# A change to a kernel

A Trainium2 kernel in raw Bass. Each change is traced through the code before it is run; then its result is given, and at the end why.

## The inputs

From the reference program:

~~~python
D_MODEL = 1024
BATCH = 1
SEQ = 256
DEPTH = 1
RNN_WIDTH = 1024
RNN_BLOCKS = 16
RNN_BLOCK_DIM = RNN_WIDTH // RNN_BLOCKS
CONV_WIDTH = 4
LRU_C = 8.0
N_HEADS = 8
HEAD_DIM = 128
ATTN_WIDTH = N_HEADS * HEAD_DIM
ROPE_DIM = HEAD_DIM // 4
ROPE_THETA = 500000.0
MOBA_BLOCK = 256
MOBA_TOPK = 3
Q_CHUNK = 256
N_EXPERTS = 32
TOP_K = 4
D_EXPERT = 1024
SWIGLU_LIMIT = 7.0
SWIGLU_ALPHA = 1.702
EXPERT_ROWS = 256
EPS = 1e-6
NEG = -1e30
kernel_name = 'hybrid_rglru_moba_moe'
_drawn_inputs = setup_inputs
def setup_inputs(seed: int = 0) -> dict:
    key = jax.random.key(seed)
    ks = jax.random.split(key, 21)
    f32 = jnp.float32
    def nrm(k, shape, scale):
        return jax.random.normal(k, shape, f32) * scale
    in_cols = 2 * RNN_WIDTH + 3 * ATTN_WIDTH + 2 * D_MODEL
    u = jax.random.uniform(ks[9], (DEPTH, RNN_WIDTH), f32, minval=0.9, maxval=0.999)
    s_lam = u ** (1.0 / LRU_C)
    return {
        'x': nrm(ks[0], (BATCH, SEQ, D_MODEL), 1.0),
        'norm_mix_g': 1.0 + nrm(ks[1], (DEPTH, D_MODEL), 0.02),
        'w_in': nrm(ks[2], (DEPTH, D_MODEL, in_cols), D_MODEL ** -0.5),
        'conv_w': nrm(ks[3], (DEPTH, CONV_WIDTH, RNN_WIDTH), CONV_WIDTH ** -0.5),
        'conv_b': nrm(ks[4], (DEPTH, RNN_WIDTH), 0.01),
        'lru_wx': nrm(ks[5], (DEPTH, RNN_BLOCKS, RNN_BLOCK_DIM, RNN_BLOCK_DIM), RNN_BLOCK_DIM ** -0.5),
        'lru_bx': nrm(ks[6], (DEPTH, RNN_WIDTH), 0.01),
        'lru_wa': nrm(ks[7], (DEPTH, RNN_BLOCKS, RNN_BLOCK_DIM, RNN_BLOCK_DIM), RNN_BLOCK_DIM ** -0.5),
        'lru_ba': nrm(ks[8], (DEPTH, RNN_WIDTH), 0.01),
        'lru_a_param': jnp.log(s_lam) - jnp.log1p(-s_lam),
        'w_proj_rnn': nrm(ks[10], (DEPTH, RNN_WIDTH, D_MODEL), RNN_WIDTH ** -0.5),
        'w_proj_attn': nrm(ks[11], (DEPTH, ATTN_WIDTH, D_MODEL), ATTN_WIDTH ** -0.5),
        'w_out': nrm(ks[12], (DEPTH, D_MODEL, D_MODEL), D_MODEL ** -0.5),
        'norm_ffn_g': 1.0 + nrm(ks[13], (DEPTH, D_MODEL), 0.02),
        'router_w': nrm(ks[14], (DEPTH, D_MODEL, N_EXPERTS), D_MODEL ** -0.5),
        'router_b': nrm(ks[15], (DEPTH, N_EXPERTS), 0.01),
        'expert_w_gu': nrm(ks[16], (DEPTH, N_EXPERTS, D_MODEL, 2 * D_EXPERT), D_MODEL ** -0.5),
        'expert_b_gu': nrm(ks[17], (DEPTH, N_EXPERTS, 2 * D_EXPERT), 0.01),
        'expert_w_down': nrm(ks[18], (DEPTH, N_EXPERTS, D_EXPERT, D_MODEL), D_EXPERT ** -0.5),
        'expert_b_down': nrm(ks[19], (DEPTH, N_EXPERTS, D_MODEL), 0.01),
        'norm_final_g': 1.0 + nrm(ks[20], (D_MODEL,), 0.02),
    }
def setup_inputs(seed=0):
    import zlib
    import numpy as np
    out = dict(_drawn_inputs(seed))
    spreads = {}
    factors = {'lru_bx': 21.683,
     'lru_ba': 34.255,
     'expert_b_gu': 8.0,
     'expert_b_down': 8.0,
     'norm_final_g': 8.727,
     'router_b': 2.706}
    for name, (base, spread) in spreads.items():
        noise = np.random.default_rng([zlib.crc32(name.encode()), seed]).standard_normal(out[name].shape)
        drawn = base * np.exp(spread * noise) if base else spread * noise
        out[name] = __import__('jax').numpy.asarray(drawn.astype(out[name].dtype))
    for name, factor in factors.items():
        out[name] = (out[name] * factor).astype(out[name].dtype)
    return out
~~~

## The kernel

This version passes the check below. Parts that the changes do not touch are left out, as marked.

~~~python
from contextlib import ExitStack
import numpy as np
import concourse.bass as bass
from concourse import mybir
D = 1024
T = 256
P = 128
KT = D // P
TT = T // P
H = 8
N_E = 32
TOP_K = 4
SLOTS = 64
PASSES = T // SLOTS
PER_PASS = N_E + 1
HALF = D // 2
EPS = 1e-6
NEG = -1e30
ROPE = 32
# ... lines 20 to 26 left out
RING = 6
# ... lines 28 to 31 left out
V_GMIX, V_CONVW, V_CONVB, V_BX, V_BA, V_AP, V_GFFN, V_GROW, N_VEC = 0, 1, 5, 6, 7, 8, 9, 10, 11
GU_RUN = 4
DN_RUN = 4
def program(nc, x, vecs, rope, w_in, lru_wx, lru_wa, w_proj_rnn, w_proj_attn, w_out,
# ... lines 36 to 41 left out
    with ctx:
        def sb(name, shape, dt=f32):
            return ctx.enter_context(nc.sbuf_tensor(name, shape, dt))
        def sem(name):
            return ctx.enter_context(nc.semaphore(name))
# ... lines 47 to 80 left out
        dn = [at(f"dn{r}", kb, [P, DN_RUN, D]) for r, kb in enumerate((64, 80, 203))]
        gfin = at("gfin", 160, [P, D])
        actT = at("actT", 164, [P, 4, P])
        y_sb = at("y_sb", 166, [P, 512])
        g1, l1, act_s = (at(n, 168 + 2 * i, [P, 512]) for i, n in enumerate(("g1", "l1", "act_s")))
        wT = [at(f"wT{i}", 174 + i, [P, T]) for i in range(2)]
# ... lines 87 to 91 left out
        actT_last, y_last = at("actT_last", 176, [P, 4, P]), at("y_last", 170, [P, 512])
        y_hold = at("y_hold", 168, [P, 4, HALF])
        squares = at("squares", 184, [P, TT, D], bf16)
        fin = at("fin", 188, [P, TT, D])
        part = [at(f"part{i}", 184 + 4 * i, [P, TT, D], bf16) for i in range(3)]
        b4 = at("b4", 196, [P, HALF])
        bdn4, gT4 = at("bdn4", 200, [P, HALF]), at("gT4", 202, [P, T])
# ... lines 99 to 108 left out
        rbb = sb("rbb", [P, N_E])
        ident = sb("ident", [P, P])
        tri = sb("tri", [P, P], bf16)
        ones = sb("ones", [P, P], bf16)
        iota = sb("iota", [P, SLOTS])
        ident4 = sb("ident4", [P, N_E + 1])
# ... lines 115 to 121 stand in the diff
        cmax = stat[0:1, 26:27]
        spare = stat[:, 27:28]
        eps = stat[:, 28:29]
        cneg, cpos = stat[:, 32:40], stat[:, 40:48]
        spu = stat[:, 48:56]
        sp2 = stat[:, 56:64]
        ss2p = stat[:, 64:68].rearrange("p (t n) -> p t n", t=TT)
        cnt_i = sb("cnt_i", [1, 1], i32)
        ps = ctx.enter_context(nc.psum_tensor("ps", [P, 8, 512], f32))
# ... lines 131 to 136 left out
        x_landed = [sem(f"x_landed{t}") for t in range(TT)]
        gathered_part, xg_part = sem("gathered_part"), sem("xg_part")
        first_landed, spare_ready = [sem(f"first_landed{i}") for i in range(2)], sem("spare_ready")
        w_landed = [sem(f"w_landed{i}") for i in range(LAND)]
        hi_ready, lo_ready, filled, evicted = sem("hi_ready"), sem("lo_ready"), sem("filled"), sem("evicted")
        gu_landed = [[sem(f"gu_landed{p}_{m}") for m in range(2)] for p in range(2)]
        early_landed = [[sem(f"early_landed{p}_{m}") for m in range(4)] for p in range(2)]
        dn_landed = [sem(f"dn_landed{r}") for r in range(3)]
        (vec_landed, rope_landed, wx_landed, wa_landed, b4_landed, rw_landed, rbb_landed,
         bdn_landed, gfin_landed, out_landed) = (sem(n + "_landed") for n in (
             "vec", "rope", "wx", "wa", "b4", "rw", "rbb", "bdn", "gfin", "out"))
        rot_landed = [sem("rotq_landed"), sem("rotk_landed")]
        consts_ready, bd_zeroed, pool_step = sem("consts_ready"), sem("bd_zeroed"), sem("pool_step")
        iota_ready, zrow_ready = sem("iota_ready"), sem("zrow_ready")
        bias_ready, dve_step = sem("bias_ready"), sem("dve_step")
        ss_ready, var_ready, sd_ready, xs_ready = (sem(n) for n in ("ss_ready", "var_ready", "sd_ready", "xs_ready"))
        xT_filled, xT_ready = sem("xT_filled"), sem("xT_ready")
        xT_hi = sem("xT_hi")
        absap_ready, expap_ready, cc_ready = sem("absap_ready"), sem("expap_ready"), sem("cc_ready")
        xc_ready, rope_done = sem("xc_ready"), sem("rope_done")
        gates_filled, gates_read, tanh_done, a_ready = (sem(n) for n in (
            "gates_filled", "gates_read", "tanh_done", "a_ready"))
        zsig_ready, sxc_ready, a2_ready, m2_ready, mult_ready, gelu_ready, hg_ready, hghi_ready, hglo_ready = (
            sem(n) for n in ("zsig_ready", "sxc_ready", "a2_ready", "m2_ready", "mult_ready", "gelu_ready",
                             "hg_ready", "hghi_ready", "hglo_ready"))
        s_filled, negmax_ready, p_exp, p_ready = (sem(n) for n in (
            "s_filled", "negmax_ready", "p_exp", "p_ready"))
        pT_filled, pT_ready, o_filled, ohi_ready, o_ready = (sem(n) for n in (
            "pT_filled", "pT_ready", "o_filled", "ohi_ready", "o_ready"))
        mixr_done, mixsum_ready, mixT_filled, mixhi_ready, mix_ready = (sem(n) for n in (
            "mixr_done", "mixsum_ready", "mixT_filled", "mixhi_ready", "mix_ready"))
        first_half = sem("first_half")
        x1_ready, ss2_ready, var2_ready, sd2_ready, rstd2_ready, hn_ready = (sem(n) for n in (
            "x1_ready", "ss2_ready", "var2_ready", "sd2_ready", "rstd2_ready", "hn_ready"))
        x1T_filled, x1T_ready, x1T_last, rw_scaled, sel0_ready = (sem(n) for n in (
            "x1T_filled", "x1T_ready", "x1T_last", "rw_scaled", "sel0_ready"))
        part0_ready, rest_ready, part1_ready, parts_ready = (sem(n) for n in (
            "part0_ready", "rest_ready", "part1_ready", "parts_ready"))
        lg_filled, negm_ready, ex_ready, mask_ready, pos_filled, pos_ready = (sem(n) for n in (
            "lg_filled", "negm_ready", "ex_ready", "mask_ready", "pos_filled", "pos_ready"))
        gates_ready, count_ready, gT_filled, gT_ready, y_opened = (sem(n) for n in (
            "gates_ready", "count_ready", "gT_filled", "gT_ready", "y_opened"))
        sel_ready, gathered, xg_ready = sem("sel_ready"), sem("gathered"), sem("xg_ready")
        gu_used, dn_used, gu_read = sem("gu_used"), sem("dn_used"), sem("gu_read")
        wT_filled, wT_ready, glu_ready, sig_ready, t_ready, act_ready = (sem(n) for n in (
            "wT_filled", "wT_ready", "glu_ready", "sig_ready", "t_ready", "act_ready"))
# ... lines 183 to 188 stand in the diff
        w_dn_rows = w_down.rearrange("l e k n -> (l e k) n")
        def most_rows(eng):
            eng.wait_ge(count_ready, 1)
            return eng.value_load(cnt_i[0:1, 0:1], min_val=0, max_val=T)
        def overflow_passes(eng, most, body):
# ... lines 194 to 210 left out
        def _(sp):
# ... lines 212 to 216 left out
            def load_early(e, m):
                par = e % 2
                src = w_gu_rows[e * D:(e + 1) * D, :].rearrange("(p k) n -> p k n", p=P)
                sp.dma_start(gu[par][m // 2][:, m % 2 * 2:m % 2 * 2 + 2, :], src[:, 2 * m:2 * m + 2, :]).then_inc(
                    early_landed[par][m], 16)
            def load_gu(row, par, wait):
                src = w_gu_rows[ds(row, D), :].rearrange("(p k) n -> p k n", p=P)
                for m in range(2):
                    wait(2 * m + 1)
                    sp.dma_start(gu[par][m][:, :, :], src[:, GU_RUN * m:GU_RUN * m + GU_RUN, :]).then_inc(
                        gu_landed[par][m], 16)
            def load_half(row, h, room):
                src = w_dn_rows[ds(row + h * HALF, HALF), :].rearrange("(p j) n -> p j n", p=P)
                sp.dma_start(dn[room][:, :, :], src).then_inc(dn_landed[room], 16)
            def load_dn(row, wait):
                for h in range(2):
                    wait(h)
                    load_half(row, h, h)
            def load_ring(j):
                sp.wait_ge(dn_used, j - 2)
                load_half(j // 2 * D, j % 2, j % 3)
            for u, src in enumerate(blocks):
                if u >= LAND:
                    sp.wait_ge(lo_ready, PIECES * (u - LAND + 1))
                src = src.rearrange("(k p) n -> p k n", p=P)
                if u == 0:
                    for i in range(2):
                        sp.dma_start(land[0][:, :, P * i:P * i + P], src[:, :, P * i:P * i + P]).then_inc(
                            first_landed[i], 16)
                    sp.dma_start(land[0][:, :, 256:512], src[:, :, 256:512]).then_inc(w_landed[0], 16)
                else:
                    sp.dma_start(land[u % LAND][:, :, :], src).then_inc(w_landed[u % LAND], 16)
                if u == 1:
                    for q in range(4):
                        sp.dma_start(b4[32 * q:32 * q + 32, :], b_gu[0, :, q * HALF:(q + 1) * HALF]).then_inc(
                            b4_landed, 16)
                    sp.wait_ge(bd_zeroed, 1)
                    for w, bd, landed in ((lru_wx, wx_bd, wx_landed), (lru_wa, wa_bd, wa_landed)):
                        for odd in range(2):
                            src = w[0].rearrange("(j o) i k -> o i j k", o=2)[odd]
                            sp.dma_start(bd[64 * odd:64 * odd + 64, :, 64 * odd:64 * odd + 64], src).then_inc(
# ... lines 258 to 262 left out
                if u == 17:
                    sp.wait_ge(filled, 29)
                    for q in range(4):
                        sp.dma_start(bdn4[32 * q:32 * q + 32, :], b_down[0, :, (q % 2) * HALF:(q % 2 + 1) * HALF]
                                     ).then_inc(bdn_landed, 16)
                if u == 4:
                    load_half(D, 0, 2)
                if u == 13:
                    sp.wait_ge(hg_ready, 1)
                    load_half(0, 1, 1)
# ... lines 273 to 279 left out
            load_half(0, 0, 0)
# ... lines 281 to 299 left out
            for e in range(4, RING):
# ... lines 301 to 303 left out
            load_gu(RING * D, 0, lambda m: sp.wait_ge(gu_used, 4 * RING + (m + 1 - 8)))
            load_ring(2 * RING - 1)
            load_gu(RING * D + D, 1, lambda m: sp.wait_ge(gu_used, 4 * RING + (m + 1 - 4)))
            load_dn(RING * D, lambda h: sp.wait_ge(dn_used, 2 * RING + (h + 1 - 2)))
            with sp.Fori(RING // 2 + 1, N_E // 2 - 1, 1) as i:
                load_gu(i * (2 * D), 0, lambda m: sp.wait_ge(gu_used, 4 * (2 * i) + (m + 1 - 8)))
                load_dn(i * (2 * D) - D, lambda h: sp.wait_ge(dn_used, 4 * i + (h + 1 - 4)))
                load_gu(i * (2 * D) + D, 1, lambda m: sp.wait_ge(gu_used, 4 * (2 * i) + (m + 1 - 4)))
                load_dn(i * (2 * D), lambda h: sp.wait_ge(dn_used, 4 * i + (h + 1 - 2)))
            E = N_E - 2
            load_gu(E * D, 0, lambda m: sp.wait_ge(gu_used, 4 * E + (m + 1 - 8)))
            load_dn((E - 1) * D, lambda h: sp.wait_ge(dn_used, 2 * E + (h + 1 - 4)))
# ... lines 316 to 322 stand in the diff
            for i, (h, a, b) in enumerate(LAST_ROWS):
                sp.wait_ge(gu_used, 4 * (N_E - 2) + 1 + h)
                sp.dma_start(dn_last[h][:, a:b, :], src[h][:, a:b, :]).then_inc(last_landed[i], 16)
            sp.wait_ge(dn_used, 2 * N_E)
            def again(p):
                with sp.Fori(0, N_E // 2, 1) as i:
                    E, row = p * N_E + 2 * i, i * (2 * D)
                    load_gu(row, 0, lambda m: sp.wait_ge(gu_used, 4 * E + (m + 1 - 8)))
                    load_dn(row, lambda h: sp.wait_ge(dn_used, 2 * E + (h + 1 - 2)))
                    load_gu(row + D, 1, lambda m: sp.wait_ge(gu_used, 4 * E + (m + 1 - 4)))
                    load_dn(row + D, lambda h: sp.wait_ge(dn_used, 2 * E + (h + 1)))
# ... lines 334 to 340 stand in the diff
        def _(pool):
            steps = [0]
            def link(ins):
                steps[0] += 1
                ins.then_inc(pool_step, 1)
                pool.wait_ge(pool_step, steps[0])
# ... lines 347 to 371 left out
        def _(pe):
            mm = nc.tensor.matmul
            def keep_clock(bank, n):
                for _ in range(n):
                    mm(ps[:, bank, :], ones[:, :], ones[:, :].unsqueeze(1).to_broadcast([P, 4, P]),
# ... lines 377 to 387 left out
            def transposed(h, bank, src_hi, src_lo, base=0, first=False):
                for c in range(2):
# ... lines 390 to 392 left out
                    for k in range(KT):
                        if first and c == 0:
                            pe.wait_ge(xT_ready, k + 1)
                        mm(to, w_hi[:, b, k, :], src_hi[:, k, :], start=k == 0, stop=False)
                        mm(to, w_hi[:, b, k, :], src_lo[:, k, :], start=False, stop=False)
                    pe.wait_ge(lo_ready, base + (2 * h + c + 1))
                    for k in range(KT):
                        last = mm(to, w_lo[:, b, k, :], src_hi[:, k, :], start=False, stop=k == KT - 1)
                last.then_inc(filled, 1)
            def by_rows_of(h, bank, src_hi, src_lo, mixing=False, between=None):
                for c in range(2):
# ... lines 404 to 410 left out
                    def times_hi(t, src):
                        rows = slice(t * P, (t + 1) * P)
                        for k in ks:
                            mm(ps[:, bank + t, :], src[:, k, rows], w_hi_rows[:, p, k % 2, :],
                               start=k == 0 and src is src_hi, stop=False)
                    def times_lo(t):
                        rows = slice(t * P, (t + 1) * P)
                        for k in ks:
                            last = mm(ps[:, bank + t, :], src_hi[:, k, rows], w_lo_rows[:, p, k % 2, :],
# ... lines 420 to 449 left out
            def lru_gates(j):
# ... lines 451 to 458 left out
                mm(ps[:, b, T:2 * T], wa_bd[:, j, :], xc[:, j, :], start=True, stop=True).then_inc(gates_filled, 1)
# ... lines 460 to 465 left out
            def scores(i):
# ... lines 467 to 473 left out
                mm(ps[:, 4 + i % 2, P:384], q[:, P:T], k, start=True, stop=True).then_inc(s_filled, 1)
# ... lines 475 to 482 left out
            def times_v(i):
# ... lines 484 to 492 left out
                mm(o[:, P:T], v1, pT[i % 2][:, T:384], start=False, stop=True).then_inc(o_filled, 1)
# ... lines 494 to 544 left out
            def logits(t, ks):
                for k in ks:
                    last = mm(ps[:, t, 0:N_E], x1T[:, k, t * P:(t + 1) * P], rw[:, k, :],
# ... lines 548 to 565 left out
            def open_y(t):
                for h in range(2):
                    last = mm(ps[:, 2 * t + h, :], ident[:, :], x_sb[:, t, h * HALF:(h + 1) * HALF],
                              start=True, stop=False)
                last.then_inc(y_opened, 1)
            def add_bias(par):
                for c in range(2):
                    for h in range(2):
                        rows = slice(32 * (2 * c + h), 32 * (2 * c + h) + 32)
                        mm(ps[64 * h:64 * h + 64, 4 + c, :], bsel[par][rows, :], b4[rows, :], start=True, stop=False)
# ... lines 576 to 583 left out
            mm(ps[:, 7, 0:N_E], tri[:, :], maskb[:, 0, :], start=True, stop=True)
            mm(ps[:, 7, N_E:2 * N_E], ones[:, :], maskb[:, 0, :], start=True, stop=False)
            mm(ps[:, 7, N_E:2 * N_E], tri[:, :], maskb[:, 1, :], start=False, stop=True)
            mm(ps[:, 7, 64:96], ones[:, :], maskb[:, 0, :], start=True, stop=False)
            mm(ps[:, 7, 64:96], ones[:, :], maskb[:, 1, :], start=False, stop=True).then_inc(pos_filled, 1)
            keep_clock(6, 3)
            def gather(buf, bank=6):
                for k in range(KT):
                    for n, (t, q) in enumerate((t, q) for t in range(TT) for q in range(3)):
                        last = mm(ps[:, bank, k * SLOTS:(k + 1) * SLOTS], part[q][:, t, k * P:(k + 1) * P],
                                  sel[buf][:, t, :], start=n == 0, stop=n == 3 * TT - 1)
                last.then_inc(gathered, 1)
            def gather_first(q):
# ... lines 597 to 600 left out
                for j in range(2):
                    for t in range(TT):
                        last = mm(ps[:, 6 + q % 2, j * SLOTS:(j + 1) * SLOTS], hn[:, t, (2 * q + j) * P:(2 * q + j + 1) * P],
# ... lines 604 to 609 left out
            def add_b_down():
                pe.wait_ge(gates_ready, 1)
                for t in range(TT):
                    last = nc.tensor.transpose(ps[:, 7, t * P:(t + 1) * P], gates4[:, t], ident[:, :])
                last.then_inc(gT_filled, 1)
                pe.wait_ge(gT_ready, 1)
                pe.wait_ge(bdn_landed, 64)
# ... lines 617 to 627 stand in the diff
                    pe.wait_ge(gu_read, E + (par + 1))
                    add_bias(par)
                for m in range(4):
                    if early:
                        pe.wait_ge(early_landed[par][m], 16 * early)
                    elif m % 2 == 0:
# ... lines 634 to 638 left out
                    for r in range(2):
                        k = 2 * m + r
                        for c in range(2):
                            for h in range(2):
                                last = mm(ps[64 * h:64 * h + 64, 4 + c, :], xg[:, k * SLOTS:(k + 1) * SLOTS],
                                          gu[par][m // 2][:, m % 2 * 2 + r, c * D + h * HALF:c * D + (h + 1) * HALF],
# ... lines 645 to 654 left out
                last.then_inc(wT_filled, 1)
            def turn_act(E, par):
                pe.wait_ge(act_ready, E + (par + 1))
                for j in range(4):
                    last = nc.tensor.transpose(ps[:, 7, j * P:(j + 1) * P], act_s[:, j * P:(j + 1) * P], ident[:, :])
# ... lines 660 to 665 stand in the diff
                pe.wait_ge(dn_landed[j % 3], 16 * (j // 3 + 1))
                return dn[j % 3]
            def down(half, room, bank=6, src=actT, js=range(DN_RUN)):
                for j in js:
                    for h in range(2):
                        last = mm(ps[64 * h:64 * h + 64, bank, :], src[:, j, half * SLOTS:(half + 1) * SLOTS],
                                  room[:, j, h * HALF:(h + 1) * HALF],
                                  start=half == 0 and j == 0, stop=half == 1 and j == DN_RUN - 1)
                return last
            def expert(E, X, par, meanwhile=None, first=False, at_once=False, early=0, second=wait_second):
                up(E, X, par, first, early, at_once)
                turn_weights(X, par)
                pe.wait_ge(sel_ready, X + (par + 2))
                if not first:
                    pe.wait_ge(y_ready, E + par)
                gather(1 - par)
                pe.wait_ge(wT_ready, E + (par + 1))
                if meanwhile:
                    meanwhile()
                elif at_once:
                    keep_clock(7, 5)
                if not (first or at_once):
                    combine(1 - par, 0)
                turn_act(E, par)
                if first or at_once:
                    keep_clock(4, 3)
                else:
                    combine(1 - par, 1)
                pe.wait_ge(actT_ready, E + (par + 1))
                pe.wait_ge(xg_ready, X + (par + 2))
                for half in range(2):
                    room = second(E + (par - at_once), half)
                    down(half, room).then_inc(dn_used, 1)
                if at_once:
                    pe.wait_ge(y_ready, E + (par + 1))
                    combine(par, 0)
                    combine(par, 1)
            def step(E, par, first=False):
# ... lines 704 to 708 left out
                if not first:
                    for half in range(2):
                        down(half, wait_second(E + (par - 1), half)).then_inc(dn_used, 1)
# ... lines 712 to 715 left out
                pe.wait_ge(y_ready, E + par)
                combine(1 - par, 0)
                combine(1 - par, 1)
            def last_step():
                e = N_E - 1
                pe.wait_ge(wT_ready, e)
                up(e - 1, e - 1, 1, early=3)
                pe.wait_ge(actT_ready, e)
                down(0, wait_second(e - 1, 0)).then_inc(dn_used, 1)
# ... lines 725 to 731 stand in the diff
                    last = down(h, dn_last[h], 4, actT_last, range(a, b))
                    if b == DN_RUN:
# ... lines 734 to 744 stand in the diff
            for par in range(2):
                expert(2, 2, par, early=2, second=wait_ring)
            for par in range(2):
                expert(RING - 2, RING - 2, par, second=wait_ring)
            with pe.Fori(RING // 2, STEPS // 2, 1) as i:
                for par in range(2):
                    expert(2 * i, 2 * i, par)
# ... lines 752 to 758 left out
            def again(p):
                pe.wait_ge(held, p)
                for b in range(4):
                    mm(ps[:, b, :], ident[:, :], y_hold[:, b, :], start=True, stop=False)
                pe.wait_ge(sel_ready, PER_PASS * p)
# ... lines 764 to 770 stand in the diff
                last.then_inc(added, 1)
            overflow_passes(pe, most, again)
        @block.scalar
        def _(act):
            A = nc.scalar.activation
            act.dma_start(vec[:, :, :], vecs.rearrange("p (n k) -> p n k", n=N_VEC)).then_inc(vec_landed, 16)
# ... lines 777 to 779 left out
            A(spare, spare, ACT.Sqrt)
            for t in range(TT):
                act.wait_ge(x_landed[t], 16)
                A(xc[:, 4 * t:4 * t + 4, :], x_sb[:, t, :].rearrange("p (c t) -> p c t", c=4), ACT.Square,
                  accum_out=ss[:, t:t + 1]).then_inc(ss_ready, 1)
                act.wait_ge(ss_ready, t + 1)
                A(rstd[:, t:t + 1], ss[:, t:t + 1], ACT.Sqrt, scale=1.0 / D, bias=eps).then_inc(sd_ready, 1)
            def split_hi(q):
# ... lines 788 to 794 left out
                A(split_to(q, True), piece(q), ACT.Copy).then_inc(hi_ready, 1)
            def evict(h):
                act.wait_ge(filled, h + 1)
                if h < 16:
                    z = (z_x, z_gate, z_q, z_k)[h // 4]
                    A(z[:, 2 * (h % 4):2 * (h % 4) + 2, :], ps[:, h % 4, :].rearrange("p (c t) -> p c t", c=2),
                      ACT.Copy).then_inc(evicted, 1)
                elif h % 2 == 1:
                    b = h // 2 % 2
                    z = (v_sb, z_gr, z_ga)[h // 4 - 4]
                    for t in range(TT):
                        A(z[:, t, 512 * b:512 * b + 512], ps[:, 2 * b + t, :], ACT.Copy).then_inc(evicted, 1)
# ... lines 807 to 816 left out
            for k in range(KT):
                if k % 2 == 0:
                    act.wait_ge(xT_filled, k // 2 + 1)
                A(x_hi[:, k, :], ps[:, 4 + k // 2, (k % 2) * T:(k % 2 + 1) * T], ACT.Copy,
                  scale=vec[:, V_GMIX, k:k + 1]).then_inc(xT_hi, 1)
# ... lines 822 to 824 left out
            A(spu, spu, ACT.Exp, scale=-1.0).then_inc(expap_ready, 1)
            def lru_sigmoids(j):
                act.wait_ge(gates_filled, j + 1)
                A(sx[:, j, :], ps[:, 4 + j % 4, 0:T], ACT.Sigmoid, bias=vec[:, V_BX, j:j + 1])
                A(sa[:, j, :], ps[:, 4 + j % 4, T:2 * T], ACT.Sigmoid, bias=vec[:, V_BA, j:j + 1]).then_inc(
                    gates_read, 1)
            def swap_rope(i, z):
                act.wait_ge(evicted, 4 + 12 + 4 * i)
                for half in range(2):
                    act.dma_start(rot[i][16 * half:16 * half + 16, :, :],
                                  z[16 * (1 - half):16 * (1 - half) + 16, :, :]).then_inc(rot_landed[i], 16)
# ... lines 836 to 844 left out
            for h in range(9, 11):
                turn(h)
                for j in range(4 * (h - 9), 4 * (h - 9) + 4):
                    A(th[:, j, :], sa[:, j, :], ACT.Tanh, scale=cpos[:, j:j + 1]).then_inc(tanh_done, 1)
            act.wait_ge(tanh_done, KT)
            for h in range(11, 13):
# ... lines 851 to 853 left out
                for j in range(4 * (h - 11), 4 * (h - 11) + 4):
                    A(sa[:, j, :], sa[:, j, :], ACT.Exp, scale=cneg[:, j:j + 1]).then_inc(a_ready, 1)
# ... lines 856 to 858 left out
            A(xc[:, :, :], sa[:, :, :], ACT.Square).then_inc(a2_ready, 1)
            turn(14)
            act.wait_ge(m2_ready, 1)
            A(th[:, :, :], th[:, :, :], ACT.Sqrt).then_inc(mult_ready, 1)
# ... lines 863 to 871 left out
            def exps(i):
# ... lines 873 to 875 left out
                A(s[:, P:384], s[:, P:384], ACT.Exp, bias=mx[:, i % 2, 1:2], scale=SCALE,
                  accum_out=sm[:, i % 2, 1:2]).then_inc(p_exp, 1)
            def keep_pT(i):
# ... lines 879 to 881 left out
                A(pT[i % 2][:, :], ps[:, 6, 0:384], ACT.Copy).then_inc(pT_ready, 1)
            def keep_o(i):
                act.wait_ge(o_filled, i + 1)
                A(o_hi[:, i, :], ps[:, 7, 0:T], ACT.Copy).then_inc(ohi_ready, 1)
            exps(0)
            for i in range(1, H + 1):
                keep_pT(i - 1)
                turn(19 + i)
                if i == 2:
                    act.wait_ge(hg_ready, 1)
                    A(hg_hi[:, :, :], z_gate[:, :, :], ACT.Copy).then_inc(hghi_ready, 1)
# ... lines 893 to 901 left out
            def keep_mix(j):
                act.wait_ge(mixT_filled, j + 1)
                A(mix_hi[:, 2 * j:2 * j + 2, :], ps[:, j, :].rearrange("p (c t) -> p c t", c=2),
                  ACT.Copy).then_inc(mixhi_ready, 1)
# ... lines 906 to 914 left out
            def square(n, t, columns):
                A(sq_out[:, t, columns], x_sb[:, t, columns], ACT.Square,
                  accum_out=ss2p[:, t, n:n + 1]).then_inc(ss2_ready, 1)
            def keep_x1T(n):
                act.wait_ge(x1T_filled, n + 1)
                A(x1T[:, 2 * n:2 * n + 2, :], ps[:, n, :].rearrange("p (c t) -> p c t", c=2),
                  ACT.Copy).then_inc(x1T_ready, 1)
            A(spare, spare, ACT.Sqrt)
# ... lines 923 to 930 left out
            A(x1T[:, 4:8, 0:P], ps[:, 2, :].rearrange("p (c t) -> p c t", c=4), ACT.Copy).then_inc(x1T_ready, 1)
# ... lines 932 to 934 left out
            A(rstd2, rstd2, ACT.Sqrt).then_inc(sd2_ready, 1)
            act.wait_ge(rstd2_ready, 1)
            A(hn_rows[:, 0], x_rows[:, 0], ACT.Copy, scale=rstd2[:, 0:1]).then_inc(hn_ready, 1)
            act.wait_ge(negm_ready, 1)
            for t in range(TT):
                A(ex[:, t, :], lg[:, t, 0:N_E], ACT.Exp, bias=negm[:, t:t + 1]).then_inc(ex_ready, 1)
            act.wait_ge(hn_ready, TT)
            for t in range(TT):
                A(part[0][:, t, :], hn[:, t, :], ACT.Copy).then_inc(part0_ready, 1)
            for t in range(TT):
                act.wait_ge(rest_ready, t + 1)
                A(part[1][:, t, :], hn[:, t, :], ACT.Copy).then_inc(part1_ready, 1)
            A(spare, spare, ACT.Sigmoid)
            def expert(E, par, meanwhile=None):
                act.wait_ge(wT_filled, E + (par + 1))
                A(wT[par][:, :], ps[:, 7, 0:T], ACT.Copy).then_inc(wT_ready, 1)
                act.wait_ge(glu_ready, E + (par + 1))
                A(act_s[:, :], g1[:, :], ACT.Sigmoid, scale=ALPHA).then_inc(sig_ready, 1)
                if meanwhile:
                    meanwhile()
                act.wait_ge(dn_used, 2 * E + 2 * (par + 1))
                A(y_sb[:, :], ps[:, 6, :], ACT.Copy).then_inc(y_ready, 1)
            def keep_gates():
                act.wait_ge(gT_filled, 1)
                A(gT4[:, :], ps[:, 7, 0:T], ACT.Copy).then_inc(gT_ready, 1)
            expert(0, 0)
            expert(0, 1, keep_gates)
            act.wait_ge(y_opened, TT)
            act.dma_start(gfin[:, :], norm_final_g.rearrange("(o n) -> o n", o=1).to_broadcast([P, D])).then_inc(
                gfin_landed, 16)
            most = most_rows(act)
            with act.Fori(1, STEPS // 2, 1) as i:
                for par in range(2):
                    expert(2 * i, par)
            def step(E, par, first=False):
                act.wait_ge(glu_ready, E + (par + 1))
                A(act_s[:, :], g1[:, :], ACT.Sigmoid, scale=ALPHA).then_inc(sig_ready, 1)
                if not first:
                    act.wait_ge(dn_used, 2 * E + 2 * par)
                    A(y_sb[:, :], ps[:, 6, :], ACT.Copy).then_inc(y_ready, 1)
                act.wait_ge(wT_filled, E + (par + 1))
                A(wT[par][:, :], ps[:, 5, 0:T], ACT.Copy).then_inc(wT_ready, 1)
# ... lines 977 to 984 left out
            A(act_s[:, :], g1[:, :], ACT.Sigmoid, scale=ALPHA).then_inc(sig_ready, 1)
            act.wait_ge(wT_filled, E + 2)
            A(wT[1][:, :], ps[:, 5, 0:T], ACT.Copy).then_inc(wT_ready, 1)
            act.wait_ge(dn_used, 2 * (E + 1))
            A(y_sb[:, :], ps[:, 6, :], ACT.Copy).then_inc(y_ready, 1)
            act.wait_ge(dn_used, 2 * (E + 2))
            A(y_last[:, :], ps[:, 4, :], ACT.Copy).then_inc(y_ready, 1)
            def again(p):
                with act.Fori(0, N_E // 2, 1) as i:
                    for par in range(2):
                        expert(p * N_E + 2 * i, par)
# ... lines 996 to 1008 stand in the diff
            V = nc.vector
            steps = [0]
            def link(ins):
                steps[0] += 1
                ins.then_inc(dve_step, 1)
                dve.wait_ge(dve_step, steps[0])
            def rsqrt_mean(total, r, t, summed, var):
                dve.wait_ge(summed, t + 1)
                V.tensor_scalar(r[:, t:t + 1], total[:, t:t + 1], 1.0 / D, EPS, ALU.mult, ALU.add).then_inc(var, 1)
            def reciprocal_of(r, t, sd):
                dve.wait_ge(sd, t + 1)
                link(V.reciprocal(r[:, t:t + 1], r[:, t:t + 1]))
            V.memset(eps, EPS)
            V.memset(spare, 1.0).then_inc(spare_ready, 1)
            for t in range(TT):
                dve.wait_ge(sd_ready, t + 1)
                V.reciprocal(rstd[:, t:t + 1], rstd[:, t:t + 1]).then_inc(var_ready, 1)
# ... lines 1026 to 1045 left out
            link(V.tensor_scalar(cpos, spu, 2.0, None, ALU.add))
            link(V.reciprocal(cpos, cpos))
# ... lines 1048 to 1050 left out
            for n in (17, 15, 13, 11, 9, 7, 5, 3):
                link(V.scalar_tensor_tensor(out=sp2, in0=sp2, scalar=1.0 / n, in1=cpos, op0=ALU.add, op1=ALU.mult))
            link(V.scalar_tensor_tensor(out=sp2, in0=sp2, scalar=1.0, in1=spu, op0=ALU.add, op1=ALU.mult))
            link(V.tensor_scalar(spu, ap, -1.0, 0.0, ALU.mult, ALU.max))
            link(V.scalar_tensor_tensor(out=sp2, in0=sp2, scalar=2.0, in1=spu, op0=ALU.mult, op1=ALU.add))
            V.tensor_scalar(cpos, sp2, LRU_C, None, ALU.mult)
            V.tensor_scalar(cneg, sp2, -LRU_C, None, ALU.mult).then_inc(cc_ready, 1)
            def conv(j):
# ... lines 1059 to 1063 left out
                link(V.tensor_scalar(xc[:, j, :], z, vec[:, V_CONVW + 3, j:j + 1], vec[:, V_CONVB, j:j + 1],
                                     ALU.mult, ALU.add))
                for back in (1, 2, 3):
                    ins = V.scalar_tensor_tensor(out=xc[:, j, back:T], in0=z[:, 0:T - back],
                                                 scalar=vec[:, V_CONVW + 3 - back, j:j + 1], in1=xc[:, j, back:T],
                                                 op0=ALU.mult, op1=ALU.add)
# ... lines 1070 to 1076 left out
            def gate_input(half):
                dve.wait_ge(gates_read, 4 * half + 4)
                js = slice(4 * half, 4 * half + 4)
                V.tensor_tensor(sx[:, js, :], sx[:, js, :], xc[:, js, :], ALU.mult).then_inc(sxc_ready, 1)
            def rotate(i, z, half):
                if half == 0:
                    dve.wait_ge(rot_landed[i], 32)
                heads = slice(4 * half, 4 * half + 4)
# ... lines 1085 to 1088 left out
                V.tensor_tensor(z, z, r, ALU.add).then_inc(rope_done, 1)
            def scan(js):
                for j in js:
                    ins = V.tensor_tensor_scan(out=xc[:, j, :], data0=sa[:, j, :], data1=sx[:, j, :], initial=0.0,
                                               op0=ALU.mult, op1=ALU.add)
# ... lines 1094 to 1118 left out
            V.scalar_tensor_tensor(out=th[:, :, :], in0=xc[:, :, :], scalar=1.0, in1=th[:, :, :],
                                   op0=ALU.add, op1=ALU.mult).then_inc(m2_ready, 1)
# ... lines 1121 to 1186 left out
            def add_attention(b):
                for t in range(TT):
# ... lines 1189 to 1194 left out
                    V.tensor_tensor(z, z, z_gr[:, t, 512 * b:512 * b + 512], ALU.add).then_inc(mixsum_ready, 1)
# ... lines 1196 to 1214 left out
            for t in range(TT):
                half = x_sb[:, t, 0:512]
                V.tensor_tensor(half, half, ps[:, 4 + t, :], ALU.add).then_inc(x1_ready, 1)
            split_both(39)
            for t in range(TT):
# ... lines 1220 to 1223 left out
                half = x_sb[:, t, 512:1024]
                V.tensor_tensor(half, half, ps[:, 6 + t, :], ALU.add).then_inc(x1_ready, 1)
# ... lines 1226 to 1235 left out
            V.tensor_scalar(rstd2, ss2, 1.0 / D, EPS, ALU.mult, ALU.add).then_inc(var2_ready, 1)
            dve.wait_ge(sd2_ready, 1)
            V.reciprocal(rstd2, rstd2).then_inc(rstd2_ready, 1)
# ... lines 1239 to 1241 left out
            for t in range(TT):
                ins = V.scalar_tensor_tensor(out=lg[:, t, 0:N_E], in0=ps[:, t, 0:N_E],
                                             scalar=rstd2[:, t:t + 1], in1=rbb[:, :], op0=ALU.mult, op1=ALU.add)
# ... lines 1245 to 1256 left out
            V.scalar_tensor_tensor(out=pos[:, :, 0:N_E], in0=ps[:, 7, 0:2 * N_E].rearrange("p (t e) -> p t e", t=TT),
                                   scalar=1.0, in1=mask[:, :, :], op0=ALU.add, op1=ALU.mult).then_inc(pos_ready, 1)
# ... lines 1259 to 1265 left out
            def gate_weights():
# ... lines 1267 to 1271 left out
                link(V.reciprocal(rsum, gsum))
# ... lines 1273 to 1288 left out
            V.memset(stat[:, 30:31], 0.0).then_inc(gu_read, 1)
# ... lines 1290 to 1317 left out
            def activation(E, par):
# ... lines 1319 to 1322 left out
                V.scalar_tensor_tensor(out=l1[:, :], in0=l1[:, :], scalar=1.0, in1=g1[:, :], op0=ALU.add, op1=ALU.mult).then_inc(
# ... lines 1324 to 1330 left out
            def expert(E, X, e, par, bank=6):
                build(e + (par + 1), 1 - par)
                activation(E, par)
                dve.wait_ge(gathered, X + (par + 2))
                take_tokens(bank)
                keep_actT(E, par)
            for par in range(2):
                expert(0, 0, 0, par)
            most = most_rows(dve)
            with dve.Fori(1, STEPS // 2, 1) as i:
                for par in range(2):
                    expert(2 * i, 2 * i, 2 * i, par)
            with dve.Fori(STEPS // 2, N_E // 2 - 1, 1) as i:
                for par in range(2):
                    expert(2 * i, 2 * i, 2 * i, par, 7)
            E = N_E - 2
            expert(E, E, E, 0, 7)
# ... lines 1348 to 1354 stand in the diff
                build(0, 0)
                dve.wait_ge(gathered, PER_PASS * p)
                take_tokens()
                with dve.Fori(0, N_E // 2, 1) as i:
                    for par in range(2):
                        expert(p * N_E + 2 * i, p * PER_PASS + 2 * i - 1, 2 * i, par)
# ... lines 1361 to 1375 stand in the diff
    a = {k: np.ascontiguousarray(v) for k, v in inputs.items()}
    rows = [a["norm_mix_g"][0], *a["conv_w"][0], a["conv_b"][0], a["lru_bx"][0], a["lru_ba"][0], a["lru_a_param"][0],
            a["norm_ffn_g"][0], a["norm_ffn_g"][0].reshape(P, KT).T.reshape(D)]
    vecs = np.ascontiguousarray(np.stack(rows).reshape(N_VEC, KT, P).transpose(2, 0, 1).reshape(P, N_VEC * KT))
    half = ROPE // 2
    inv = (500000.0 ** (-np.arange(half, dtype=np.float32) * np.float32(2.0 / ROPE))).astype(np.float32)
# ... lines 1382 to 1399 left out
~~~

## The check

Each version is built for the chip and then run in the instruction-level simulator with its race detector on. The run must end, and the outputs must be finite and agree with the reference within bounds. A version can fail by a data race, a semaphore race, a deadlock, NaN or inf, wrong values, a read of memory that it has not written, or a refusal by the build. The simulator fills memory that was never written with NaN and refuses most reads of bytes that still belong to an earlier tile.

## Change 1, to the kernel above

~~~diff
--- before.py
+++ after.py
@@ -115,7 +115,8 @@
         stat = sb("stat", [P, 72])
         ss, rstd = stat[:, 0:2], stat[:, 2:4]
         ss2, rstd2 = stat[:, 4:6], stat[:, 6:8]
-        ss3, rstd3 = stat[:, 8:10], stat[:, 10:12]
+        base3, rstd3 = stat[:, 8:10], stat[:, 10:12]
+        ss3 = stat[:, 68:72].rearrange("p (t h) -> p t h", t=TT)
         negm, gsum, rsum = stat[:, 12:14], stat[:, 14:16], stat[:, 16:18]
         mx = stat[:, 18:22].rearrange("p (b t) -> p b t", b=2)
         sm = stat[:, 22:26].rearrange("p (b t) -> p b t", b=2)
@@ -183,6 +184,8 @@
         actT_filled, actT_ready, y_ready = sem("actT_filled"), sem("actT_ready"), sem("y_ready")
         added, held = sem("added"), sem("held")
         last_landed = [sem(f"last_landed{i}") for i in range(len(LAST_ROWS))]
+        pair_landed = [sem(f"pair_landed{i}") for i in range(2)]
+        base3_ready, rstd3_ready, half_ready = sem("base3_ready"), sem("rstd3_ready"), sem("half_ready")
         moe_done, ss3_ready, sd3_ready, fin_ready = (sem(n) for n in (
             "moe_done", "ss3_ready", "sd3_ready", "fin_ready"))
         w_gu_rows = w_gu.rearrange("l e k n -> (l e k) n")
@@ -316,7 +319,12 @@
             for m in range(4):
                 sp.wait_ge(gu_used, 4 * E + (m + 1 - 4))
                 load_early(E + 1, m)
-            load_dn(E * D, lambda h: sp.wait_ge(dn_used, 2 * E + (h + 1 - 2)))
+            sp.wait_ge(dn_used, 2 * E - 1)
+            load_half(E * D, 0, 0)
+            src = w_dn_rows[E * D + HALF:(E + 1) * D, :].rearrange("(p j) n -> p j n", p=P)
+            sp.wait_ge(dn_used, 2 * E)
+            for i in range(2):
+                sp.dma_start(dn[1][:, 2 * i:2 * i + 2, :], src[:, 2 * i:2 * i + 2, :]).then_inc(pair_landed[i], 16)
             most = most_rows(sp)
             src = [w_dn_rows[(N_E - 1) * D + h * HALF:(N_E - 1) * D + (h + 1) * HALF, :].rearrange(
                 "(p j) n -> p j n", p=P) for h in range(2)]
@@ -334,7 +342,7 @@
             overflow_passes(sp, most, again)
             sp.wait_ge(fin_ready, 1)
             sp.dma_start(out[0, 0:P, :], fin[:, 0, :]).then_inc(out_landed, 16)
-            sp.wait_ge(fin_ready, 3)
+            sp.wait_ge(fin_ready, 2)
             sp.dma_start(out[0, P:2 * P, HALF:D], fin[:, 1, HALF:D]).then_inc(out_landed, 16)
             sp.wait_ge(out_landed, 16 * 3)
         @block.gpsimd
@@ -617,11 +625,13 @@
                 for q in range(4):
                     t, rows = q // 2, slice(32 * q, 32 * q + 32)
                     mm(ps[:, q, :], gT4[rows, t * P:(t + 1) * P], bdn4[rows, :], start=False, stop=False)
-            def combine(par, t, y=y_sb, stop=False):
+            def combine_bank(par, b, y=y_sb, stop=False):
+                t, h = b // 2, b % 2
+                return mm(ps[:, b, :], wT[par][64 * h:64 * h + 64, t * P:(t + 1) * P], y[64 * h:64 * h + 64, :],
+                          start=False, stop=stop)
+            def combine(par, t):
                 for h in range(2):
-                    last = mm(ps[:, 2 * t + h, :], wT[par][64 * h:64 * h + 64, t * P:(t + 1) * P],
-                              y[64 * h:64 * h + 64, :], start=False, stop=stop)
-                return last
+                    combine_bank(par, 2 * t + h)
             def up(E, X, par, first=False, early=0, over=False):
                 if not first:
                     pe.wait_ge(xg_ready, X + (par + 1))
@@ -660,6 +670,9 @@
                 last.then_inc(actT_filled, 1)
             def wait_second(e, half):
                 pe.wait_ge(dn_landed[half], 16 * e + 16 * (5 - RING))
+                return dn[half]
+            def wait_over(e, half):
+                pe.wait_ge(dn_landed[half], 16 * e + 16 * (5 - RING - half))
                 return dn[half]
             def wait_ring(e, half):
                 j = 2 * e + half
@@ -725,7 +738,10 @@
                 pe.wait_ge(gu_read, e + 2)
                 turn_weights(e - 1, 1, 5)
                 turn_act(e - 1, 1)
-                down(1, wait_second(e - 1, 1)).then_inc(dn_used, 1)
+                for i in range(2):
+                    pe.wait_ge(pair_landed[i], 16)
+                    last = down(1, dn[1], js=range(2 * i, 2 * i + 2))
+                last.then_inc(dn_used, 1)
                 pe.wait_ge(actT_ready, e + 1)
                 for i, (h, a, b) in enumerate(LAST_ROWS):
                     pe.wait_ge(last_landed[i], 16)
@@ -734,11 +750,13 @@
                         last.then_inc(dn_used, 1)
                 pe.wait_ge(y_ready, e)
                 pe.wait_ge(wT_ready, e + 1)
-                for t in range(TT):
-                    combine(0, t)
-                    if t == 0:
-                        pe.wait_ge(y_ready, e + 1)
-                    combine(1, t, y_last, stop=True).then_inc(moe_done, 1)
+                combine_bank(0, 0)
+                combine_bank(0, 1)
+                pe.wait_ge(y_ready, e + 1)
+                for b in range(4):
+                    if b >= 2:
+                        combine_bank(0, b)
+                    combine_bank(1, b, y_last, stop=True).then_inc(moe_done, 1)
             expert(0, 0, 0, lambda: open_y(0), first=True, early=1, second=wait_ring)
             expert(0, 0, 1, add_b_down, early=1, second=wait_ring)
             most = most_rows(pe)
@@ -764,7 +782,7 @@
                 gather(0)
                 with pe.Fori(0, N_E // 2, 1) as i:
                     for par in range(2):
-                        expert(p * N_E + 2 * i, p * PER_PASS + 2 * i - 1, par, at_once=True)
+                        expert(p * N_E + 2 * i, p * PER_PASS + 2 * i - 1, par, at_once=True, second=wait_over)
                 for b in range(4):
                     last = mm(ps[:, b, :], zrow[0:1, :], ones[0:1, :].unsqueeze(1).to_broadcast([1, 4, P]),
                               start=False, stop=True)
@@ -996,13 +1014,19 @@
                 act.wait_ge(added, p)
             overflow_passes(act, most, again)
             A(spare, spare, ACT.Sqrt)
-            for t in range(TT):
-                act.wait_ge(moe_done, t + 1)
-                A(squares[:, t, :].rearrange("p (h n) -> p h n", h=2), ps[:, 2 * t:2 * t + 2, :], ACT.Square,
-                  accum_out=ss3[:, t:t + 1]).then_inc(ss3_ready, 1)
-                act.wait_ge(ss3_ready, t + 1)
-                A(rstd3[:, t:t + 1], ss3[:, t:t + 1], ACT.Sqrt, scale=1.0 / D, bias=eps).then_inc(sd3_ready, 1)
-            act.wait_ge(fin_ready, 2)
+            for b in range(4):
+                t, h = b // 2, b % 2
+                act.wait_ge(moe_done, b + 1)
+                A(squares[:, t, h * HALF:(h + 1) * HALF], ps[:, b, :], ACT.Square,
+                  accum_out=ss3[:, t, h:h + 1]).then_inc(ss3_ready, 1)
+                if h == 1:
+                    act.wait_ge(ss3_ready, b + 1)
+                    act.wait_ge(base3_ready, t + 1)
+                    A(rstd3[:, t:t + 1], ss3[:, t, 1:2], ACT.Sqrt, scale=1.0 / D, bias=base3[:, t:t + 1]).then_inc(
+                        sd3_ready, 1)
+            act.wait_ge(rstd3_ready, 1)
+            A(fin[:, 1, 0:HALF], fin[:, 1, 0:HALF], ACT.Copy, scale=rstd3[:, 1:2]).then_inc(half_ready, 1)
+            act.wait_ge(half_ready, 1)
             act.dma_start(out[0, P:2 * P, 0:HALF], fin[:, 1, 0:HALF]).then_inc(out_landed, 16)
         @block.vector
         def _(dve):
@@ -1348,7 +1372,7 @@
             activation(E, 1)
             keep_actT(E, 1, actT_last)
             def again(p):
-                dve.wait_ge(moe_done, TT)
+                dve.wait_ge(moe_done, 2 * TT)
                 V.tensor_copy(y_hold[:, :, :], ps[:, 0:4, :]).then_inc(held, 1)
                 V.tensor_scalar(pos[:, :, :], pos[:, :, :], -float(SLOTS), None, ALU.add).then_inc(pos_ready, 1)
                 dve.wait_ge(pos_ready, p + 1)
@@ -1361,15 +1385,26 @@
                 dve.wait_ge(added, p)
             overflow_passes(dve, most, again)
             dve.wait_ge(gfin_landed, 16)
+            def times_gain(b):
+                t, h = b // 2, b % 2
+                dve.wait_ge(moe_done, b + 1)
+                V.tensor_tensor(fin[:, t, h * HALF:(h + 1) * HALF], ps[:, b, :], gfin[:, h * HALF:(h + 1) * HALF], ALU.mult)
+            def base_of(t):
+                dve.wait_ge(ss3_ready, 2 * t + 1)
+                V.tensor_scalar(base3[:, t:t + 1], ss3[:, t, 0:1], 1.0 / D, EPS, ALU.mult, ALU.add).then_inc(
+                    base3_ready, 1)
+            times_gain(0)
+            base_of(0)
+            times_gain(1)
+            times_gain(2)
             reciprocal_of(rstd3, 0, sd3_ready)
-            V.scalar_tensor_tensor(out=fin[:, 0, :].rearrange("p (h n) -> p h n", h=2), in0=ps[:, 0:2, :],
-                                   scalar=rstd3[:, 0:1], in1=gfin[:, :].rearrange("p (h n) -> p h n", h=2),
-                                   op0=ALU.mult, op1=ALU.mult).then_inc(fin_ready, 1)
-            reciprocal_of(rstd3, 1, sd3_ready)
-            for h in range(2):
-                V.scalar_tensor_tensor(out=fin[:, 1, h * HALF:(h + 1) * HALF], in0=ps[:, 2 + h, :],
-                                       scalar=rstd3[:, 1:2], in1=gfin[:, h * HALF:(h + 1) * HALF],
-                                       op0=ALU.mult, op1=ALU.mult).then_inc(fin_ready, 1)
+            V.tensor_scalar(fin[:, 0, :], fin[:, 0, :], rstd3[:, 0:1], None, ALU.mult).then_inc(fin_ready, 1)
+            base_of(1)
+            times_gain(3)
+            dve.wait_ge(sd3_ready, 2)
+            V.reciprocal(rstd3[:, 1:2], rstd3[:, 1:2]).then_inc(rstd3_ready, 1)
+            dve.wait_ge(rstd3_ready, 1)
+            V.tensor_scalar(fin[:, 1, HALF:D], fin[:, 1, HALF:D], rstd3[:, 1:2], None, ALU.mult).then_inc(fin_ready, 1)
 def kernel(**inputs):
     import concourse.bacc as bacc
     from concourse.bass_utils import run_bass_kernel_spmd as run
~~~

### Trace

1. The hunks in order:
 - `stat`: `base3` takes columns 8:10 and `ss3` moves to 68:72 as [P,2,2].
 - New semaphores: `pair_landed[0..1]`, `base3_ready`, `rstd3_ready`, `half_ready`.
 - SP: the second down half of expert 30 becomes two DMAs into `dn[1]` on `pair_landed`.
 - SP tail: the last store waits for `fin_ready` 2, not 3.
 - PE: `combine_bank`, `wait_over`, a split `down` in `last_step`, and a bank-by-bank ending with four `moe_done` increments. The overflow experts use `wait_over`.
 - ACT: four squares, square roots biased by `base3`, and scaling of `fin[:, 1, 0:HALF]`.
 - DVE: `again` waits for `moe_done` 4. The tail becomes `times_gain`, `base_of` and in-place scaling.

2. Stat columns. `stat` is [P, 72], so 68:72 is in bounds, and `ss2p` ends at 68. The printed names cover 0:29, 30:31 and 32:68; none overlaps 68:72. `base3` has its writer in `base_of`, `ss3[:, t, h]` in the accumulator output of square 2t+h. All three readers wait: `base_of(t)` on `ss3_ready` 2t+1, the square root on `ss3_ready` 2t+2 and on `base3_ready` t+1.

3. Semaphore budget. Five are added. The printed declarations come to roughly 140, with few lines left out, against the 256 on the core in the Trainium skill's overview, of which some are reserved.

4. Split load. With E = 30, the old waits were 2E-1 = 59 for h=0 and 2E = 60 for h=1. The new lines wait for the same 59 and 60. Value 60 means that both downs of expert 29 have completed, so `dn[1]` is free. The source begins at E*D+HALF and has the same `(p j)` layout as `load_half`. Pieces j = 0:2 and 2:4 fill the room. PE waits for 16 on each piece's own semaphore, then runs js 0,1 and 2,3. `start` is false for half 1 and `stop` holds at j=3. The single `dn_used` increment still comes from the last matmul.

5. Does the missing increment on `dn_landed[1]` starve a later wait? The ring gives 12 loads over three rooms, 4 each. For e=6, `wait_second` asks for 16·5 = 80, the fifth load. Room 0 at e=30 asks for 464 = 29 loads, which is 4+25. Room 1 now has 28 loads. In the first overflow pass the first expert has E=32, par=0, so e=31. Half 0 asks for 16·31-16 = 480, load 30; that is the pass's first. Half 1 with `wait_over` asks for 16·31-32 = 464, load 29, and 28+1 = 29. Later trips rise by 16 on both sides, so the counts match exactly and neither wait is early.

6. `combine` no longer returns or takes `y` and `stop`. The printed callers in `expert` and `step` use neither; the one that did is replaced.

7. `last_step` ending. Banks 0 and 1 take `y_sb` of expert 30 after `y_ready` 31. Then `y_ready` 32 comes, and banks 0..3 take `y_last`, with banks 2 and 3 first taking `y_sb`. Is `y_sb` overwritten between? The increment to 32 belongs to the copy into `y_last`, at 170 KiB, while `y_sb` is at 166. An overflow pass writes `y_sb` only after further `dn_used` increments, behind these matmuls on PE. Each bank receives both contributions once, and `moe_done` b+1 follows bank b's final write. `again` waits for 4, so `y_hold` copies four completed banks before PE reopens them on `held`.

8. `fin` is now written as early as `moe_done` 1. It occupies 188..196 KiB, over `part[1]` and `part[2]`; `squares` lies over `part[0]`. PE's gathers precede the matmul that raises `moe_done`, and the Trainium skill's TensorE page says matmuls complete in program order. If overflow passes run, both consumers first pass `wait_ge(added, p)`. `b4` starts at 196, outside.

9. Cycle check. DVE: gain 0, base 0 on `ss3_ready` 1, gains 1 and 2, then `sd3_ready` 1. ACT: squares 0 and 1, then `base3_ready` 1, which DVE gives after square 0. Next ACT squares banks 2 and 3 and wants `base3_ready` 2; DVE gives it at `ss3_ready` 3, after its first reciprocal and scaling. `gain(2)` needs only PE's bank 2. Finally `sd3_ready` 2, `rstd3_ready` 1, and both halves proceed. No cycle.

10. Same-engine reads on DVE. `times_gain(0)` and `(1)` carry no increment, yet `fin[:, 0, :]` is read later. `reciprocal_of` links a later DVE instruction and waits for its completion; VectorE's queue is strict FIFO, and the printed `cpos` then `cneg ... cc_ready` leans on the same cumulative completion for `cpos`. So both products have landed, and so has `rstd3[:, 0:1]`. For row tile 1, `times_gain(3)` precedes the reciprocal signalling `rstd3_ready`, and DVE waits on it. ACT waits on it too, covering `times_gain(2)` and the scalar. The two engines then write disjoint halves.

11. Arithmetic. `base3` = s0/D + EPS and the root takes s1/D + `base3`: the full mean square. Then (ps·gain)·(1/root) is the old product reordered. `tensor_tensor` has only one PSUM input, and the `[P,1]` bias and scalar are legal forms. `fin[:, 1]` is fp32 in place with identical read and write addresses, so no partial overlap arises.

12. Outputs. `fin_ready` 1 covers all of `fin[:, 0]`, 2 covers the upper half of tile 1. ACT waits for `half_ready` before its own store. Three stores give 48, as awaited.

13. Do ACT and DVE meet in a PSUM bank? Both are released by `moe_done` b+1: ACT squares `ps[:, b, :]`, DVE multiplies it. The old tail ordered them through `sd3_ready`. Both are reads, so no bytes are disputed. The Trainium skill's PSUM page does say that on silicon two engines reading one bank and quadrant collide. Whether this check counts read with read is not stated. The printed code hints at tolerance: ACT raises `xT_hi` per k while two k share bank 4+k//2, and PE awaits `xT_ready` per k; the DVE lines that would settle it are left out.

14. Weighing. The counts, orders and values all close. The riskiest new access is the unordered pair of bank reads in step 13; as a data race it is closed by both being reads after PE's `moe_done`. As a bank conflict it stays the one way to fail. The forecast is a pass.

Verdict before the run: it passes the check (chance of passing: 80 in 100).

### Result

The version failed with a data race.

~~~text
PsumBankConflict: PSUM bank conflict (core 0): Activation READ(ps) and the earlier DVE READ(ps) both use PSUM bank 0, partitions 0-31, and nothing orders them: the earlier instruction is DVE instruction #662 and engine Activation is only synchronized with DVE instructions through #661.
Prior Instruction I-6104 : DVE TensorTensor wait:S[moe_done]>=1 out=[dt.float32@fin_118_set:[[2048, 128], [1, 512]]] in=[dt.float32@ps_set:[[4096, 128], [1, 512]], dt.float32@gfin_97_set:[[1024, 128], [1, 512]]] op=AluOpType.mult 
Current Instruction I-5126 : ACT Activation wait:S[moe_done]>=1 out=[dt.bfloat16@squares_117_set:[[2048, 128], [1, 512]], dt.float32@stat_set+68:[[72, 128], [1, 1]]] in=[dt.float32@ps_set:[[4096, 128], [1, 512]], 0, 1, 0] func=ActivationFunctionType.Square  update:S[ss3_ready]++1
~~~

## Trying a fix

Step 13 found it: DVE #662, `times_gain(0)`, and ACT's square both read bank 0 after `moe_done` 1, and the check counts the pair. Banks 1 to 3 repeat it. Each gain must follow its square; `ss3_ready` b+1 signals that and implies `moe_done` b+1.

~~~diff
--- before.py
+++ after.py
@@ -1388,5 +1388,5 @@
             def times_gain(b):
                 t, h = b // 2, b % 2
-                dve.wait_ge(moe_done, b + 1)
+                dve.wait_ge(ss3_ready, b + 1)
                 V.tensor_tensor(fin[:, t, h * HALF:(h + 1) * HALF], ps[:, b, :], gfin[:, h * HALF:(h + 1) * HALF], ALU.mult)
             def base_of(t):
~~~

All four bank pairs become ordered, square first, gain second. No cycle arises: square 2 needs `base3_ready` 1, which follows only square 0, and square 3 is issued before ACT asks for `base3_ready` 2. DVE and ACT may still work on different banks at once. The risk left is a fault hidden behind the first, such as the unlinked products in `fin`, though the link and `rstd3_ready` should cover them. Chance of passing: 90 in 100.

The patched version passed the check.

The run confirms that waiting on `ss3_ready` cures the conflict; the patched version was not run on a chip. Given up is the overlap of square and gain on one bank; `times_gain(2)`, placed before the first reciprocal, now also holds `fin_ready` 1 behind square 2. "Each gain must follow its square": the reverse order would serve too. "which follows only square 0": `base_of(0)` also follows `gfin_landed` and `times_gain(0)`.

## Why change 1 failed

The deciding rule comes from the Trainium skill's PSUM page: ScalarE and VectorE may not use one bank and quadrant at the same time, even for two reads. Before the change, `reciprocal_of(rstd3, t, sd3_ready)` held DVE until ACT had squared both banks of tile t.

A chip would likely be harmed too: that page measured such reads raising `PSUM_COLLISION`, mostly with wrong data. This kernel on a chip: not run.

The trace in hindsight. Step 13 found the exact pair, wrote "Both are reads, so no bytes are disputed", and then recalled the collision rule without holding the change to it. The rule concerns the bank, not bytes. Its support, that the printed code "hints at tolerance", was no evidence: the per-k `xT_hi` increments show nothing about when DVE reads those banks.

Step 14 repeated the error by calling the pair closed "as a data race", and forecast a pass although it wrote "As a bank conflict it stays the one way to fail". Step 9 noted that "`gain(2)` needs only PE's bank 2", which shows the gap, but tested the waits only for a cycle.

The `dn_landed` counts in step 5 recount correctly: 464, 480 and 464.

To carry over. When a change lets two of TensorE, ScalarE and VectorE access one PSUM bank and quadrant, look for a wait that orders the two accesses; two reads collide as well.
